# A change to a kernel

A Trainium2 kernel in Tile for eight cores. Each change is traced through the code before it is run; then its result is given, and at the end why.

## The inputs

From the reference program:

~~~python
D_MODEL = 1024
BATCH = 1
SEQ = 256
DEPTH = 1
A_HEADS = 8
A_HEAD_DIM = 64
A_WIDTH = A_HEADS * A_HEAD_DIM
MOBA_BLOCK = 256
MOBA_TOPK = 3
MOBA_QCHUNK = 128
M_HEADS = 4
M_HEAD_DIM = 128
M_WIDTH = M_HEADS * M_HEAD_DIM
M_CONV = 4
M_CHUNK = 64
N_EXPERTS = 32
TOP_K = 4
D_FF = 1024
SWIGLU_LIMIT = 7.0
SWIGLU_ALPHA = 1.702
MOE_BLOCK = 256
ROPE_THETA = 10000.0
EPS = 1e-6
NEG = -1e30
IN_SIZES = (A_WIDTH, A_WIDTH, A_WIDTH, M_WIDTH, M_WIDTH, M_WIDTH, M_WIDTH, M_HEADS, M_HEADS, D_MODEL, D_MODEL)
IN_SPLITS = tuple(sum(IN_SIZES[:i + 1]) for i in range(len(IN_SIZES) - 1))
IN_COLS = sum(IN_SIZES)
kernel_name = 'hybrid_moba_mlstm_moe_block'
_drawn_inputs = setup_float32
def setup_float32(seed: int = 0) -> dict:
    key = jax.random.key(0)
    ks = jax.random.split(key, 18)
    f32 = jnp.float32
    L = DEPTH
    def nrm(k, shape, scale):
        return jax.random.normal(k, shape, f32) * scale
    return {
        'x': nrm(ks[0], (BATCH, SEQ, D_MODEL), 1.0),
        'norm_mix_w': 1.0 + nrm(ks[1], (L, D_MODEL), 0.02),
        'w_in': nrm(ks[2], (L, D_MODEL, IN_COLS), D_MODEL ** -0.5),
        'm_conv_w': nrm(ks[3], (L, M_CONV, 2 * M_WIDTH), M_CONV ** -0.5),
        'm_conv_b': nrm(ks[4], (L, 2 * M_WIDTH), 0.01),
        'm_gate_bias': jnp.concatenate([nrm(ks[5], (L, M_HEADS), 0.1),
                                        3.0 + 3.0 * jax.random.uniform(ks[6], (L, M_HEADS), f32)], axis=-1),
        'm_head_norm_w': 1.0 + nrm(ks[7], (L, M_WIDTH), 0.02),
        'w_branch': nrm(ks[8], (L, A_WIDTH + M_WIDTH, D_MODEL), A_WIDTH ** -0.5),
        'w_out': nrm(ks[9], (L, D_MODEL, D_MODEL), D_MODEL ** -0.5),
        'norm_ffn_w': 1.0 + nrm(ks[10], (L, D_MODEL), 0.02),
        'w_router': nrm(ks[11], (L, D_MODEL, N_EXPERTS), D_MODEL ** -0.5),
        'b_router': nrm(ks[12], (L, N_EXPERTS), 0.01),
        'w_mlp1': nrm(ks[13], (L, N_EXPERTS, D_MODEL, 2 * D_FF), D_MODEL ** -0.5),
        'b_mlp1': nrm(ks[14], (L, N_EXPERTS, 2 * D_FF), 0.01),
        'w_mlp2': nrm(ks[15], (L, N_EXPERTS, D_FF, D_MODEL), D_FF ** -0.5),
        'b_mlp2': nrm(ks[16], (L, N_EXPERTS, D_MODEL), 0.01),
        'norm_final_w': 1.0 + nrm(ks[17], (D_MODEL,), 0.02),
    }
def setup_float32(seed=0):
    import zlib
    import numpy as np
    out = dict(_drawn_inputs(seed))
    spreads = {}
    factors = {'m_conv_b': 3.531,
     'm_head_norm_w': 2.82,
     'b_mlp1': 8.0,
     'b_mlp2': 8.0,
     'norm_final_w': 2.869}
    for name, (base, spread) in spreads.items():
        noise = np.random.default_rng([zlib.crc32(name.encode()), seed]).standard_normal(out[name].shape)
        drawn = base * np.exp(spread * noise) if base else spread * noise
        out[name] = __import__('jax').numpy.asarray(drawn.astype(out[name].dtype))
    for name, factor in factors.items():
        out[name] = (out[name] * factor).astype(out[name].dtype)
    return out
def setup_inputs():
    return {k: jnp.asarray(v).astype(jnp.bfloat16) for k, v in setup_float32(0).items()}
~~~

## The kernel

This version passes the check below. Parts that the changes do not touch are left out, as marked.

~~~python
import math
import numpy as np
import concourse.bass as bass
from concourse import mybir
from concourse.replica_groups import PhysicalAddress, get_dma_mask_from_physical, logical_to_physical_core_id
AXES = ("core_a", "core_b", "hbm")
GROUPS = [list(range(8))]
F32, BF, F16 = mybir.dt.float32, mybir.dt.bfloat16, mybir.dt.float16
I32, U32 = mybir.dt.int32, mybir.dt.uint32
ALU = mybir.AluOpType
ACT = mybir.ActivationFunctionType
AX = mybir.AxisListType
EPS = 1e-6
CAP = 64
DEPTH = 4
def input_shard_spec():
    return {
        "w_branch": (None, None, AXES),
        "w_out": (None, None, AXES),
        "w_router": (None, AXES, None),
        "w_mlp1": (None, AXES, None, None),
        "b_mlp1": (None, AXES, None),
        "w_mlp2": (None, AXES, None, None),
        "b_mlp2": (None, AXES, None),
    }
def _tables():
    inv = 10000.0 ** (-np.arange(0, 64, 2, dtype=np.float32) / 64)
    ang = np.arange(256, dtype=np.float32)[:, None] * inv[None, :]
    cs = np.zeros((128, 256), np.float16)
    cos, sin = np.cos(ang).T, np.sin(ang).T
    cs[0:32] = cs[32:64] = cos
    cs[64:96] = -sin
    cs[96:128] = sin
    return cs
def kernel(tc, ins, outs):
    nc = tc.nc
    V, S, G, T = nc.vector, nc.scalar, nc.gpsimd, nc.tensor
    x_d = ins["x"]
    w_in = ins["w_in"]
    w1_d, w2_d = ins["w_mlp1"], ins["w_mlp2"]
    cs_np = _tables()
    cs_d = nc.inline_tensor(cs_np, name="ropetab")
    S.preload_act_table_set("natural_log_exp_and_others")
    NB = 15
    wp = tc.alloc_tile_pool(name="wts", bufs=NB)
    cp = tc.alloc_tile_pool(name="cst", bufs=1)
    pp = tc.alloc_tile_pool(name="ps", bufs=8, space=bass.MemoryType.PSUM)
    mp = tc.alloc_tile_pool(name="mix", bufs=1)
    mx_pool = tc.alloc_tile_pool(name="mixa", bufs=1)
    def bank(name, dt=F32, parts=128):
        n = 512 if dt == F32 else 1024
        return pp.tile([128, n], dt, name=name, tag="b")
    nmr = mp.tile([128, 128], BF, name="nmr")
    V.memset(nmr[:], 0.0)
    S.dma_start(out=nmr[0:8, :], in_=ins["norm_mix_w"][0, :].rearrange("(k p) -> k p", p=128))
    x_sb = mx_pool.tile([128, 2, 1024], BF, name="x_sb")
    nc.sync.dma_start(out=x_sb[:, 0, :], in_=x_d[0, 0:128, :])
    S.dma_start(out=x_sb[:, 1, :], in_=x_d[0, 128:256, :])
    cs = mp.tile([128, 256], F16, name="cs")
    S.dma_start(out=cs[:], in_=cs_d[:, :])
    pid = nc.partition_id()
    half = pid % 2
    hm = pid // 2
    chunk_dmas = []
    SYNC = mybir.DependencyInfo(mybir.DependencyClass.Sync, mybir.DependencyReason.DATA)
    def bounded_by(d, n):
        if len(chunk_dmas) >= n:
            tc.add_manual_dep(d.ins, chunk_dmas[-n].ins.name, SYNC, reason="bounded load queue")
        chunk_dmas.append(d)
    gown = mp.tile([128, 8], BF, name="gown")
    nc.sync.dma_start(out=gown[:], in_=w_in[0, bass.ds(pid * 128, 128), 3584:3592])
    wreg = mp.tile([128, 8, 512], BF, name="wreg")
    for i in range(4):
        chunk_dmas.append(nc.sync.dma_start(
            out=wreg[:, 2 * i:2 * i + 2, :],
            in_=w_in[0, 256 * i:256 * i + 256, bass.ds(pid * 512, 512)].rearrange("(k p) c -> p k c", p=128)))
    wg = mp.tile([128, 8, 256], BF, name="wg")
    rowc = mp.tile([128, 128], BF, name="rowc")
    rows = cp.tile([128, 128], BF, name="rows")
    wu = cp.tile([128, 256], BF, name="wu")
# ... lines 81 to 84 left out
    epsc = cp.tile([128, 1], F32, name="epsc")
    V.memset(epsc[:], EPS)
    lc = cp.tile([128, 2], F32, name="lc")
    V.memset(lc[:, 0:1], 7.0)
    V.memset(lc[:, 1:2], 14.0)
    mhalf = cp.tile([128, 2], F32, name="mhalf")
    V.memset(mhalf[:], -0.5)
    one32 = cp.tile([128, 1], F32, name="one32")
    V.memset(one32[:], 1.0)
    def warm(n, w=2):
        b = bank("wm")
        for _ in range(n):
            T.matmul(b[:, 0:256 * w], lhsT=wu[:, 0:128], rhs=wu[:].unsqueeze(1).to_broadcast([128, w, 256]), start=True, stop=True)
    warm(12, 1)
    cw = ins["m_conv_w"]
    vi = mp.tile([128, 128], F32, name="vi")
    G.iota(vi[:], [[1, 128]], base=0, channel_multiplier=-1, allow_small_or_imprecise_dtypes=True)
    cb = mp.tile([1, 256], BF, name="cb")
    gb8 = mp.tile([128, 8], BF, name="gb8")
    for j in range(2):
        G.dma_start(out=rowc[4 * j:4 * j + 4, :], in_=cw[0, :, bass.ds(hm * 128 + 512 * j, 128)])
        G.dma_start(out=cb[:, 128 * j:128 * j + 128], in_=ins["m_conv_b"][0:1, bass.ds(hm * 128 + 512 * j, 128)])
    G.dma_start(out=gb8[:], in_=ins["m_gate_bias"][0, :].partition_broadcast(128))
    for i in range(2):
        bounded_by(nc.sync.dma_start(
            out=wg[:, 4 * i:4 * i + 4, :],
            in_=w_in[0, 512 * i:512 * i + 512, bass.ds(3592 + half * 1024 + hm * 256, 256)].rearrange("(k p) c -> p k c", p=128)), DEPTH)
    wb = mp.tile([128, 8, 128], BF, name="wb")
    for j in range(2):
        bounded_by(nc.sync.dma_start(out=wb[:, 4 * j:4 * j + 4, :], in_=ins["w_branch"][0, 512 * j:512 * j + 512, :].rearrange("(p r) c -> p r c", r=4)), DEPTH)
    wo = mp.tile([128, 8, 128], BF, name="wo")
    bounded_by(nc.sync.dma_start(out=wo[:], in_=ins["w_out"][0, :, :].rearrange("(p r) c -> p r c", r=8)), DEPTH + 2)
    quad = cp.tile([128, 128], F32, name="quad")
    iota64 = cp.tile([128, CAP], F16, name="iota64")
    G.iota(iota64[:], [[1, CAP]], base=0, channel_multiplier=0, allow_small_or_imprecise_dtypes=True)
    iota = iota64[:]
    xo = cp.tile([128, 2, 128], BF, name="xo")
    selt = cp.tile([128, 128], F16, name="selt")
    wf4 = cp.tile([128, 256], BF, name="wf4")
    wr = cp.tile([128, 32], BF, name="wr")
    brr = cp.tile([1, 32], BF, name="brr")
    ew = cp.tile([1, 8], F32, name="ew")
    ew_d = nc.inline_tensor(np.array([[1, 2, 4, 8, 16, 16, 16, 16]], np.float32), name="ewtab")
    own = cp.tile([128, 4], F32, name="own")
    own_d = nc.inline_tensor(np.arange(32, dtype=np.float32).reshape(8, 4), name="owntab")
    b2 = cp.tile([4, 1024], BF, name="b2")
    NL = len(chunk_dmas)
    def load_c(e, i, pool, bounded=True):
        t = pool.tile([128, 4096], BF, name="wt", tag="wt") if bounded else pool
# ... lines 134 to 158 left out
                bounded_by(d, DEPTH + 1 if n < 1 else DEPTH - 1 if n == 3 else DEPTH if n < 4 * NB - 4 else 2 * DEPTH if n < 4 * NB + 4 else 4 * DEPTH)
        return t
    order = [(e, i) for e in range(4) for i in range(6)]
    wch = {}
    for e, i in order[:NB]:
        wch[e, i] = load_c(e, i, wp)
    MS = tc.manual_schedule(engines={mybir.EngineType.PE, mybir.EngineType.Activation, mybir.EngineType.DVE, mybir.EngineType.SP})
    MS.__enter__()
    mean = mp.tile([128, 128], BF, name="mean")
    V.memset(mean[:], 1.0 / 128)
    ones32 = mp.tile([128, 128], F32, name="ones32")
    V.memset(ones32[:], 1.0)
    idf = cp.tile([128, 128], F16, name="idf")
    suf = cp.tile([128, 128], F16, name="suf")
    slf = mp.tile([128, 128], F16, name="slf")
    idb = cp.tile([128, 128], BF, name="idb")
    id16, su, sl = idf[:], suf[:], slf[:]
    V.tensor_scalar(idb[:], vi[:], 0.0, None, ALU.is_equal)
    V.tensor_scalar(id16, vi[:], 0.0, None, ALU.is_equal)
    V.tensor_scalar(su, vi[:], 0.5, None, ALU.is_ge)
    V.tensor_scalar(sl, vi[:], -0.5, None, ALU.is_lt)
    neg = mp.tile([128, 128], BF, name="neg")
    V.tensor_scalar(neg[:], su, -1e30, None, ALU.mult)
    def rsq(out, in_):
        ln = cp.tile(list(out.shape), F32, name="rsq_ln", tag=f"rsq{out.shape[1]}")
        S.activation(ln[:], in_, ACT.Ln, bias=epsc[0:out.shape[0], :])
        S.activation(out, ln[:], ACT.Exp, scale=-0.5)
    def rsq_pow(out, in_):
        G.tensor_tensor(out, in_, mhalf[:, 0:in_.shape[1]], ALU.pow)
    ss = mp.tile([128, 2], F32, name="ss")
    rr = mp.tile([128, 2], F32, name="rr")
    junk = mx_pool.tile([128, 1024], BF, name="junk")
    xnT = mp.tile([128, 8, 256], BF, name="xnT")
    coln = mp.tile([128, 8], F32, name="coln")
    colc = mp.tile([128, 8], F32, name="colc")
    diag = mp.tile([128, 8, 128], BF, name="diag")
    gbc = mp.tile([128, 2], F32, name="gbc")
    gw = mp.tile([128, 8, 2], BF, name="gw")
    diag32 = mp.tile([128, 2, 128], F32, name="diag32")
    rbc = mp.tile([128, 256], F32, name="rbc")
    SEL = mp.tile([128, 256], F16, name="SEL")
    for t in range(2):
        S.activation(junk[:], x_sb[:, t, :], ACT.Square, scale=1.0 / 32, accum_out=ss[:, t:t + 1])
    rsq(rr[:], ss[:])
    tps = {}
    gT = mp.tile([8, 128], BF, name="gT")
    gall = mp.tile([8, 8, 128], BF, name="gall")
    def flip_x(t, q):
        tp = bank("tp", BF)
        for k in range(4):
            T.transpose(tp[:, k * 128:(k + 1) * 128], x_sb[:, t, (4 * q + k) * 128:(4 * q + k + 1) * 128], idb[:])
        tps[t, q] = tp[:, 0:512].rearrange("p (k c) -> p k c", k=4)
    def evac_x(t, q):
        V.tensor_tensor(xnT[:, 4 * q:4 * q + 4, t * 128:(t + 1) * 128], tps[t, q],
                        coln[:, 4 * q:4 * q + 4].unsqueeze(2).to_broadcast([128, 4, 128]), ALU.mult)
    ncp = bank("ncp", BF)
    T.transpose(ncp[:, 0:128], nmr[:], idb[:])
    V.tensor_copy(coln[:], ncp[:, 0:8])
    for t in range(2):
        for q in range(2):
            flip_x(t, q)
    gtp = bank("gtp", BF)
    T.transpose(gtp[0:8, 0:128], gown[:], idb[:])
    S.copy(gT[:], gtp[0:8, 0:128])
    snd = mp.tile([128, 8, 256], F16, name="snd")
    rcv = mp.tile([128, 8, 256], F16, name="rcv")
    first = tc.collective(replica_groups=GROUPS, shared_outs=[gall[:], rcv[:]], sems=2)
    c = first.__enter__()
    inc = c.remote_dma_broadcast_einops(gall[:], gT[:], remote_sem=c.sems[0], repeat="R p f -> S p R f")
    c.wait_inc(c.sems[0], inc, acquire=[gall[:]])
    for q in range(2):
        for t in range(2):
            evac_x(t, q)
    for t in range(2):
        V.tensor_scalar(diag32[:, t, :], vi[:], 0.0, rr[:, t:t + 1], ALU.is_equal, ALU.mult)
    V.tensor_copy(xo[:], x_sb[:, :, bass.ds(pid * 128, 128)])
    mx_pool.release()
    lp = tc.alloc_tile_pool(name="mixb", bufs=1, reuse_waits="tile")
    def proj(out, lhs):
        for k in range(8):
            T.matmul(out, lhsT=lhs(k), rhs=xnT[:, k, :], start=k == 0, stop=k == 7)
    for at, lo, n in ((0, 0, 64), (64, 32, 32), (96, 0, 32), (192, 0, 64)):
        V.tensor_copy(SEL[:, at:at + n], idf[:, bass.ds(half * 64 + lo, n)])
    V.tensor_copy(SEL[:, 128:192], idf[:, bass.ds(64 - half * 64, 64)])
    fold = mp.tile([128, 128], F16, name="fold")
    V.tensor_copy(fold[:], id16)
    for q in range(2):
        o = fold[:, 64 - 64 * q:128 - 64 * q]
        V.tensor_tensor(o, o, id16[:, 64 * q:64 * q + 64], ALU.add)
    for j in range(2):
        V.tensor_copy(gbc[:, j:j + 1], gb8[:, bass.ds(hm + 4 * j, 1)])
    rp = bank("rp")
    pb = [bank(f"pb{b}") for b in range(4)]
    for kq in range(4):
        if kq == 2:
            for t in range(2):
                T.matmul(rp[:, t * 128:t * 128 + 128], lhsT=ones32[:], rhs=diag32[:, t, :], start=True, stop=True)
            S.copy(rbc[:], rp[:, 0:256])
            cc = bank("cc", BF)
            T.transpose(cc[:, 0:128], rowc[:], idb[:])
        for b in range(4):
            for k in (2 * kq, 2 * kq + 1):
                T.matmul(pb[b][:, 0:256], lhsT=wreg[:, k, 128 * b:128 * b + 128], rhs=xnT[:, k, :], start=k == 0, stop=k == 7)
    def taps(js):
        for j in js:
            V.tensor_scalar(diag[:, j, :], idb[:], colc[:, j:j + 1], None, ALU.mult)
    V.tensor_copy(colc[:], cc[:, 0:8])
    taps(range(4))
    for b in range(4):
        V.tensor_tensor(snd[:, 2 * b, :], pb[b][:, 0:256], rbc[:], ALU.mult)
        S.copy(snd[:, 2 * b + 1, :], snd[:, 2 * b, :])
    g8p = bank("g8p", BF)
    for k in range(8):
        T.transpose(g8p[:, 8 * k:8 * k + 8], gall[:, k, :], idb[0:8, 0:8])
    g8 = g8p[:, 0:64].rearrange("p (k c) -> p k c", k=8)
    for j in range(2):
        V.tensor_copy(gw[:, :, j:j + 1], g8[:, :, bass.ds(hm + 4 * j, 1)])
    inc = c.remote_dma_broadcast_einops(rcv[:], snd[:], remote_sem=c.sems[1], rearrange="R p S f -> S p R f")
    c.wait_inc(c.sems[1], inc, acquire=[rcv[:]])
    first.__exit__(None, None, None)
    def mt(name, n=256, dt=F32, parts=128):
        return lp.tile([parts, n], dt, name=name)
    G.dma_start(out=rows[80:81, 64:128], in_=ins["m_head_norm_w"][0:1, bass.ds(pid * 64, 64)])
    G.dma_start(out=rows[8:16, :], in_=ins["norm_ffn_w"][0, :].rearrange("(k p) -> k p", p=128))
    G.dma_start(out=rows[81:82, :], in_=ins["norm_ffn_w"][0:1, bass.ds(pid * 128, 128)])
    G.dma_start(out=rows[16:80, :], in_=ins["b_mlp1"][0, :, :].rearrange("e (b p) -> (e b) p", p=128))
    wfr = mp.tile([1, 1024], BF, name="wfr")
    G.dma_start(out=wfr[:], in_=ins["norm_final_w"][:].rearrange("(a b) -> a b", a=1))
    vj = mp.tile([128, 32], I32, name="vj")
    G.iota(vj[:], [[1, 32]], base=256, channel_multiplier=-2, allow_small_or_imprecise_dtypes=True)
    G.dma_start(out=wr[:], in_=ins["w_router"][0, :, :])
    G.dma_start(out=brr[:], in_=ins["b_router"][0:1, :])
    G.dma_start(out=ew[:], in_=ew_d[:, :])
    G.dma_start(out=own[:], in_=own_d[bass.ds(pid, 1), :].partition_broadcast(128))
    G.dma_start(out=b2[:], in_=ins["b_mlp2"][0, :, :])
    fz, iz = bank("gf")[:, 0:256], bank("gi")[:, 0:256]
    for j in range(2):
        proj((fz, iz)[j], lambda k: gw[:, k, 1 - j:2 - j].to_broadcast([128, 128]))
    cps = bank("cps", BF)
    T.transpose(cps[:, 0:128], rows[:], idb[:])
    ggp = bank("ggp")
    for j in range(2):
        proj(ggp[:, 256 * j:256 * j + 256], lambda k: wg[:, k, 128 * j:128 * j + 128])
    fa, fm, ac = mt("fa"), mt("fm"), mt("ac")
    fzs, izs = fm, ac
    fe = fl = fa
    V.tensor_tensor(fzs[:], fz, rbc[:], ALU.mult)
    S.activation(fa[:], fzs[:], ACT.Abs, bias=gbc[:, 1:2])
    S.activation(fe[:], fa[:], ACT.Exp, scale=-1.0)
    S.activation(fl[:], fe[:], ACT.Ln, bias=one32[:])
    S.preload_act_table_set("exp_and_others")
    ge = mt("ge", 512)
    ggf = ge
    mga = lp.tile([128, 8, 256], F16, name="mga")
    S.copy(ggf[:], ggp[:])
    gsd = mga[:, 0:2, :]
    grv = mga[:, 2, :]
    for j in range(2):
        G.tensor_tensor(gsd[:, j, :], ggf[:, 256 * j:256 * j + 256], rbc[:], ALU.mult)
    with tc.collective(replica_groups=GROUPS, shared_outs=[grv], sems=2) as c:
        passed = c.remote_sem_update_broadcast(c.sems[1]).ins
        for arm in tc.SwitchCoreId([mybir.EngineType.Pool]):
            node = arm.node_id_4
            me, peer = [logical_to_physical_core_id(q, node, trn_type="TRN2") for q in (arm.logical, arm.logical ^ 1)]
            to = PhysicalAddress.from_phys(peer, node_id=node)
            free = get_dma_mask_from_physical(me, peer)
            mask = sum(1 << q for q in [q for q in range(16) if free >> q & 1][:8])
            c.remote_dma(grv, gsd[:, 1 - arm.logical % 2, :], remote_sem=c.sems[0], pid=to.pnc, routing_id=to.rid, dma_engine_mask=mask)
        c.wait_inc(c.sems[0], 8, acquire=[grv])
        c.wait_inc(c.sems[1], passed.remote_sem_inc(), acquire=[grv])
    taps(range(4, 8))
    V.tensor_scalar(fm[:], fzs[:], gbc[:, 1:2], 0.0, ALU.add, ALU.min)
    V.tensor_tensor(izs[:], iz, rbc[:], ALU.mult)
    bc, mc = mt("bc"), mt("mc")
    V.tensor_tensor_scan(bc[:], fm[:], fl[:], 0.0, ALU.add, ALU.subtract)
    V.scalar_tensor_tensor(ac[:], izs[:], gbc[:, 0:1], bc[:], ALU.add, ALU.subtract)
    V.tensor_tensor_scan(mc[:], ac[:], ac[:], 0.0, ALU.max, ALU.max)
    acol = mt("acol", 2)
    aj = mt("aj", 128)
    for t in range(2):
        V.scalar_tensor_tensor(aj[:], id16, 1.0, ac[:, t * 128:(t + 1) * 128], ALU.mult, ALU.mult, accum_out=acol[:, t:t + 1])
    tq, tk, kk = mt("tq", 256, F16), mt("tk", 256, F16), mt("kk", 256, F16)
    mx = mt("mx", 256)
    for t in range(2):
        V.scalar_tensor_tensor(mx[:, t * 128:(t + 1) * 128], sl, 1e30, mc[:, t * 128:(t + 1) * 128], ALU.mult, ALU.add)
    en = mt("en")
    bm = dd = en
    V.tensor_tensor(bm[:], bc[:], mc[:], ALU.add)
    wt = mt("wt_", 384)
    cols = cp.tile([128, 128], F32, name="cols")
    V.tensor_copy(cols[:], cps[:, 0:128])
    z = bank("z")
    for j in range(2):
        lo, hi = j * 256, j * 256 + 256
        T.matmul(z[:, lo:hi], lhsT=cb[0:1, j * 128:(j + 1) * 128], rhs=ones[0:1, :], start=True, stop=False)
        for sh in range(4):
            T.matmul(z[:, lo + sh:hi], lhsT=diag[:, j * 4 + 3 - sh, :], rhs=rcv[:, 3 + j, 0:256 - sh], start=False, stop=sh == 3)
    qk = bank("qk")
    for j in range(2):
        T.matmul(qk[:, 256 * j:256 * j + 256], lhsT=SEL[:, 0:128], rhs=rcv[:, j, :], start=True, stop=True)
    op_ = bank("op_")
    T.matmul(op_[64:128, 0:256], lhsT=SEL[:, 0:64], rhs=rcv[:, 6, :], start=True, stop=True, tile_position=(0, 64))
    ze = mt("ze", 512)
    zq = mt("zq", 512, F16)
    S.activation(ze[:], z[:], ACT.Tanh, scale=0.5)
    oe = mt("oe")
    ohf = oe[64:128, :]
    S.activation(ohf, op_[64:128, 0:256], ACT.Tanh, scale=0.5)
    S.activation(wt[:, 0:128], mx[:, 0:128], ACT.Exp, bias=acol[:, 0:1], scale=-1.0)
    S.activation(wt[:, 128:256], mc[:, 128:256], ACT.Exp, bias=acol[:, 0:1], scale=-1.0)
    S.activation(wt[:, 256:384], mx[:, 128:256], ACT.Exp, bias=acol[:, 1:2], scale=-1.0)
    S.activation(en[:], bm[:], ACT.Exp, scale=-1.0)
    V.tensor_tensor(tk[:], qk[:, 256:512], cs[:], ALU.mult)
    V.scalar_tensor_tensor(zq[:], ze[:], 1.0, z[:], ALU.add, ALU.mult)
    V.tensor_tensor(tq[:], qk[:, 0:256], cs[:], ALU.mult)
    vp = bank("vp")
    v_sb = lp.tile([128, 2, 192], F16, name="v_sb")
    for t in range(2):
        for r, lo, n, at in ((2, 0, 64, 0), (5, 128, 128, 64)):
            T.matmul(vp[:, t * 192 + at:t * 192 + at + n], lhsT=rcv[:, r, t * 128:(t + 1) * 128], rhs=SEL[:, lo:lo + n], start=True, stop=True)
    S.copy(v_sb[:], vp[:, 0:384].rearrange("p (t c) -> p t c", t=2))
    kkp = bank("kkp")
    T.matmul(kkp[:, 0:256], lhsT=fold[:], rhs=tk[:], start=True, stop=True)
    S.copy(kk[:], kkp[:, 0:256])
    sp = bank("sp")
    T.matmul(sp[:, 0:256], lhsT=zq[:, 256:384], rhs=zq[:, 0:256], start=True, stop=True)
    T.matmul(sp[:, 256:384], lhsT=zq[:, 384:512], rhs=zq[:, 128:256], start=True, stop=True)
    cw_t = mt("cw_t", 384, F16)
    V.scalar_tensor_tensor(cw_t[:], sp[:, 0:384], 0.25 * 128.0 ** -0.5, wt[:], ALU.mult, ALU.mult)
    sc = bank("sc")
    T.matmul(sc[:, 0:128], lhsT=idb[:], rhs=neg[:], start=True, stop=False)
    T.matmul(sc[:, 256:384], lhsT=idb[:], rhs=neg[:], start=False, stop=False)
    T.matmul(sc[:, 0:128], lhsT=tq[:, 0:128], rhs=kk[:, 0:128], start=False, stop=False)
    T.matmul(sc[:, 128:256], lhsT=tq[:, 128:256], rhs=kk[:, 0:128], start=False, stop=False)
    T.matmul(sc[:, 256:384], lhsT=tq[:, 128:256], rhs=kk[:, 128:256], start=False, stop=True)
    den, num = bank("den")[:, 0:256], bank("num")[:, 0:256]
    T.matmul(num, lhsT=v_sb[:, 0, 64:192], rhs=cw_t[:, 0:256], start=True, stop=False)
    T.matmul(num[:, 128:256], lhsT=v_sb[:, 1, 64:192], rhs=cw_t[:, 256:384], start=False, stop=True)
    T.matmul(den, lhsT=ones[:, 0:128], rhs=cw_t[:, 0:256], start=True, stop=False)
    T.matmul(den[:, 128:256], lhsT=ones[:, 0:128], rhs=cw_t[:, 256:384], start=False, stop=True)
    smx, snb, sm, srs = mt("smx", 2), mt("snb", 2), mt("sm", 2), mt("srs", 2)
    pe, pn = mt("pe", 384), mt("pn", 384, F16)
    ysnd = lp.tile([128, 256], F16, name="ysnd")
    hsq, hr, hg = mt("hsq", 256, BF), mt("hr"), mt("hg")
    pT = mt("pT", 384, F16)
    wq4 = lp.tile([128, 1], F32, name="wq4")
    V.tensor_scalar(wq4[64:128, :], cols[64:128, 80:81], 0.25, None, ALU.mult)
    V.tensor_scalar(ohf, ohf, 1.0, wq4[64:128, :], ALU.add, ALU.mult)
    S.activation(hsq[:], num, ACT.Square)
    V.tensor_reduce(smx[:, 0:1], sc[:, 0:128], AX.X, ALU.max)
    V.tensor_reduce(smx[:, 1:2], sc[:, 128:384], AX.X, ALU.max)
    V.tensor_scalar(snb[:], smx[:], -0.125, None, ALU.mult)
    V.scalar_tensor_tensor(dd[:], den, -1.0, en[:], ALU.mult, ALU.max)
    V.tensor_tensor(dd[:], dd[:], den, ALU.max)
    S.activation(pe[:, 0:128], sc[:, 0:128], ACT.Exp, bias=snb[:, 0:1], scale=0.125, accum_out=sm[:, 0:1])
    S.activation(pe[:, 128:384], sc[:, 128:384], ACT.Exp, bias=snb[:, 1:2], scale=0.125, accum_out=sm[:, 1:2])
    S.activation(dd[:], dd[:], ACT.Square, scale=math.sqrt(EPS))
    S.preload_act_table_set("natural_log_exp_and_others")
    msp = bank("msp")
    T.matmul(msp[:, 0:256], lhsT=mean[:], rhs=hsq[:], start=True, stop=True)
    V.tensor_tensor(hg[64:128, :], num[64:128, :], ohf, ALU.mult)
    V.reciprocal(srs[:], sm[:])
    V.tensor_scalar(pn[:, 0:128], pe[:, 0:128], srs[:, 0:1], None, ALU.mult)
    V.tensor_scalar(pn[:, 128:384], pe[:, 128:384], srs[:, 1:2], None, ALU.mult)
    V.tensor_tensor(hr[:], dd[:], msp[:, 0:256], ALU.add)
    ptp = bank("ptp", F16)
    for j in range(3):
        T.transpose(ptp[:, j * 128:(j + 1) * 128], pn[:, j * 128:(j + 1) * 128], id16)
    V.tensor_copy(pT[:], ptp[:, 0:384])
    S.activation(hr[:], hr[:], ACT.Ln)
    S.activation(hr[:], hr[:], ACT.Exp, scale=-0.5)
    yap = bank("yap")
    T.matmul(yap[0:64, 0:256], lhsT=v_sb[:, 0, 0:64], rhs=pT[:, 0:256], start=True, stop=False)
    T.matmul(yap[0:64, 128:256], lhsT=v_sb[:, 1, 0:64], rhs=pT[:, 256:384], start=False, stop=True)
    S.mul(ysnd[0:64, :], yap[0:64, 0:256], 0.5)
    V.tensor_tensor(ysnd[64:128, :], hg[64:128, :], hr[64:128, :], ALU.mult)
    gd = ge
    yall = lp.tile([128, 8, 256], F16, name="yall")
    def gather(dst, src, **kw):
        with tc.collective(replica_groups=GROUPS, shared_outs=[dst], sems=1) as c:
            inc = c.remote_dma_broadcast_einops(dst, src, remote_sem=c.sems[0], **kw)
            c.wait_inc(c.sems[0], inc, acquire=[dst])
    hb = [yall[:, 4 * j:4 * j + 4, :] for j in range(2)]
    with tc.collective(replica_groups=GROUPS, shared_outs=hb, sems=2) as c:
        incs = [c.remote_dma_broadcast_einops(hb[j], ysnd[64 * j:64 * j + 64, :], remote_sem=c.sems[j], repeat="R (i j) f -> S (R i) j f", sizes={"j": 4}) for j in range(2)]
        for j in range(2):
            c.wait_inc(c.sems[j], incs[j], acquire=[hb[j]])
    S.preload_act_table_set("exp_and_others")
    gv = ge[:].rearrange("p (j c) -> p j c", j=2)
    S.activation(gv[:, bass.ds(half, 1), :], gsd[:, bass.ds(half, 1), :], ACT.Tanh, scale=0.5)
    S.activation(gv[:, bass.ds(1 - half, 1), :], grv.unsqueeze(1), ACT.Tanh, scale=0.5)
    xops = bank("xops", BF)
    for t in range(2):
        T.transpose(xops[:, t * 128:(t + 1) * 128], xo[:, t, :], idb[:])
    xoT = mp.tile([128, 256], BF, name="xoT")
    V.tensor_copy(xoT[:], xops[:, 0:256])
    wrs = cp.tile([128, 32], F32, name="wrs")
    V.tensor_scalar(wrs[:], wr[:], cols[:, 81:82], None, ALU.mult)
    brp = bank("brp")
    T.matmul(brp[:, 0:32], lhsT=ones[0:1, 0:128], rhs=brr[:], start=True, stop=True)
    wfp = bank("wfp")
    for j in range(4):
        T.matmul(wfp[32 * j:32 * j + 32, 0:256], lhsT=ones[0:1, 0:32], rhs=wfr[0:1, 256 * j:256 * j + 256], start=True, stop=True, tile_position=(0, 32 * j))
    S.copy(wf4[:], wfp[:, 0:256])
    br = cp.tile([128, 32], F32, name="br")
    V.tensor_copy(br[:], brp[:, 0:32])
    pa, pm = bank("pa"), bank("pm")
    for j, o in enumerate((pa, pm)):
        for r in range(4):
            T.matmul(o[:, 0:256], lhsT=wb[:, 4 * j + r, :], rhs=yall[:, 4 * j + r, :], start=r == 0, stop=r == 3)
    m1, m2, mg = fm, bc, mt("mg", 256, F16)
    V.scalar_tensor_tensor(m1[:], gd[:, 0:256], 1.0, pa[:, 0:256], ALU.add, ALU.mult)
    V.scalar_tensor_tensor(m2[:], gd[:, 256:512], 1.0, pm[:, 0:256], ALU.add, ALU.mult)
    V.tensor_tensor(mg[:], m1[:], m2[:], ALU.add)
    gather(mga[:], mg[:], repeat="R (i j) f -> S (R i) j f", sizes={"j": 8})
    warm(34, 1)
    hTp = bank("hTp")
    for r in range(8):
        T.matmul(hTp[:, 0:256], lhsT=wo[:, r, :], rhs=mga[:, r, :], start=r == 0, stop=r == 7)
    hT = mc
    V.tensor_tensor(hT[:], hTp[:, 0:256], xoT[:], ALU.add)
    hop = [bank("hop0"), bank("hop1")]
    pay = lp.tile([128, 194], F32, name="pay")
    payf = pay[:, 128:194]
    payh = pay[:, 0:128].bitcast(F16)
    hj = ac
    for t in range(2):
        T.matmul(hop[t][:, 0:128], lhsT=idb[:], rhs=xo[:, t, :], start=True, stop=False)
        for r in range(8):
            T.matmul(hop[t][:, 0:128], lhsT=mga[:, r, t * 128:(t + 1) * 128], rhs=wo[:, r, :], start=False, stop=r == 7)
    up = bank("up")
    for t in range(2):
        T.matmul(up[:, t * 32:(t + 1) * 32], lhsT=hT[:, t * 128:(t + 1) * 128], rhs=wrs[:], start=True, stop=True)
    warm(50, 1)
    S.activation(hj[:, 0:128], hop[0][:, 0:128], ACT.Square, scale=1.0 / 32, accum_out=payf[:, 64:65])
    V.tensor_copy(payh[:, 128:256], hop[1][:, 0:128])
    S.copy(payh[:, 0:128], hop[0][:, 0:128])
    V.tensor_copy(payf[:, 0:64], up[:, 0:64])
    S.activation(hj[:, 128:256], hop[1][:, 0:128], ACT.Square, scale=1.0 / 32, accum_out=payf[:, 65:66])
    at = mt("at", 2)
    V.tensor_scalar(vj[:], vj[:], 31, None, ALU.bitwise_and)
# ... lines 500 to 506 left out
    pall = cp.tile([128, 8, 194], F32, name="pall")
# ... lines 508 to 511 left out
    ep = tc.alloc_tile_pool(name="moe", bufs=1)
    NB2 = 3
    wq = tc.alloc_tile_pool(name="wts2", bufs=NB2, reuse_waits="tile")
    for e, i in order[NB:NB + 1]:
        wch[e, i] = load_c(e, i, wq)
    def et(name, n, dt=F32, **kw):
        return ep.tile([128, n], dt, name=name, **kw)
# ... lines 519 to 523 left out
    lg = ep.tile([128, 2, 32], F32, name="lg")
    tv = ep.tile([128, 2, 8], F32, name="tv")
    ti = ep.tile([128, 2, 8], U32, name="ti")
# ... lines 527 to 532 left out
    gsub = ep.tile([128, 2, 4], F32, name="gsub")
    V.tensor_tensor(gsub[:], tv[:, :, 0:4], tv[:, :, 0:1].to_broadcast([128, 2, 4]), ALU.subtract)
    gex = ep.tile([128, 2, 4], F32, name="gex")
    S.activation(gex[:], gsub[:], ACT.Exp)
    eq = ep.tile([128, 2, 4, 4], F32, name="eq")
    V.tensor_tensor(
        eq[:], ti[:, :, 0:4].unsqueeze(2).to_broadcast([128, 2, 4, 4]),
        own[:].unsqueeze(1).unsqueeze(3).to_broadcast([128, 2, 4, 4]), ALU.is_equal)
    mskh = ep.tile([128, 8], F16, name="mskh")
    with nc.allow_low_precision("zero-one mask"):
        V.tensor_reduce(mskh[:], eq[:].rearrange("p t e j -> p (t e) j"), AX.X, ALU.add)
    pos = bank("pos")
# ... lines 545 to 549 left out
    pm_ = ep.tile([128, 8], F32, name="pm_")
    V.tensor_scalar(pm_[:], mskh[:], -1024.0, 1024.0, ALU.mult, ALU.add)
    posm = ep.tile([128, 8], F32, name="posm")
    V.tensor_tensor(posm[:], pos[:, 0:8], pm_[:], ALU.add)
    posb = [posm]
    for blk in range(1, 4):
        pb_ = ep.tile([128, 8], F32, name=f"posb{blk}")
        G.tensor_scalar(pb_[:], posm[:], float(-CAP * blk), None, ALU.add)
        posb.append(pb_)
    def onehot0():
        P = ep.tile([128, 2, 4, CAP], F16, name="P", tag="P4")
        oh = ep.tile([128, 2, 4, CAP], F16, name="oh", tag="oh4")
        for t in range(2):
            V.tensor_tensor(oh[:, t], iota.unsqueeze(1).to_broadcast([128, 4, CAP]),
                            posm[:, t * 4:t * 4 + 4].unsqueeze(2).to_broadcast([128, 4, CAP]), ALU.is_equal)
        S.mul(P[:, 0], oh[:, 0], r2[:, 0:1])
        V.tensor_scalar(P[:, 1], oh[:, 1], r2[:, 1:2], None, ALU.mult)
        return oh, P
    def onehot(es, blk):
        ne = len(es)
        P = ep.tile([128, 2, ne, CAP], F16, name="P", tag=f"P{ne}")
        oh = ep.tile([128, 2, ne, CAP], F16, name="oh", tag=f"oh{ne}")
        shp = [128, ne, CAP]
        for t in range(2):
            pc = posb[blk][:, t * 4 + es[0]:t * 4 + es[0] + ne].unsqueeze(2).to_broadcast(shp)
            V.tensor_tensor(oh[:, t], iota.unsqueeze(1).to_broadcast(shp), pc, ALU.is_equal)
            V.tensor_scalar(P[:, t], oh[:, t], r2[:, t:t + 1], None, ALU.mult)
        return oh, P
    evac = []
    def pick(P, ne, mid=None):
        xg = ep.tile([128, 8, ne * CAP], F16, name="xg", tag=f"xg{ne}")
        per = 2 if ne == 4 else 8
        for k0 in range(0, 8, per):
# ... lines 583 to 588 left out
            if k0 & per:
                for k in range(per):
                    S.mul(xg[:, k0 + k, :], bv[:, k, :], cols[:, 8 + k0 + k:9 + k0 + k])
            else:
                evac.append(V.tensor_tensor(xg[:, k0:k0 + per, :], bv, cols[:, 8 + k0:8 + k0 + per].unsqueeze(2).to_broadcast([128, per, ne * CAP]), ALU.mult))
            if mid is not None and k0 == per:
                mid()
        return xg
    def gated(oh, es):
        ne = len(es)
        Pg = ep.tile([128, 2, ne, 2, CAP], BF, name="Pg", tag=f"Pg{ne}")
        for t in range(2):
            gc = gow[:, t * 4 + es[0]:t * 4 + es[0] + ne].unsqueeze(2).to_broadcast([128, ne, CAP])
            for d in range(2):
                V.tensor_tensor(Pg[:, t, :, d, :], oh[:, t], gc, ALU.mult)
        return Pg
    def flip(oh, es, pgt=None, Pg=None):
# ... lines 606 to 608 left out
        if pgt is None:
            pgt = ep.tile([128, ne, 256], BF, name="pgt", tag=f"pgt{ne}", bufs=2)
        pb = bank("pgp", BF)
        for i in range(ne):
            for t in range(2):
                o = i * 256 + t * 128
                T.transpose(pb[:, o:o + 128], Pg[:, t, i, :, :], idb[:])
        S.copy(pgt[:], pb[:, 0:ne * 256])
        return pgt
    cth, cs2 = ep.tile([1, 4], F32, name="cth"), ep.tile([1, 2], F32, name="cs2")
    for i in range(2):
        V.scalar_tensor_tensor(cth[:], pos[0:1, 8:12], CAP * (1 + i) + 0.5, ew[:, 4 * i:4 * i + 4], ALU.is_ge, ALU.mult, accum_out=cs2[:, i:i + 1])
    case = ep.tile([1, 1], I32, name="case")
    V.tensor_scalar(case[:], cs2[:, 0:1], cs2[:, 1:2], 16.0, ALU.add, ALU.min)
    engs = [mybir.EngineType.PE, mybir.EngineType.Activation, mybir.EngineType.DVE, mybir.EngineType.SP]
    idx = {}
    def look():
        cv = nc.values_load(case[0:1, 0:1], engines=engs, min_val=0, max_val=16)
        idx.update({e: cv for e in engs})
        tc.switch_hint({e: cv for e in engs[:3]}, 17, label="moe")
# ... lines 629 to 636 left out
    ggt = ep.tile([128, 2, 4], F32, name="ggt")
    V.tensor_tensor(ggt[:], gex[:], grc[:].unsqueeze(2).to_broadcast([128, 2, 4]), ALU.mult)
    geq = ep.tile([128, 2, 4, 4], F32, name="geq")
# ... lines 640 to 642 left out
    gob = ep.tile([128, 8], BF, name="gob")
    V.tensor_copy(gob[:], gow[:])
    def gate_mm(hb, b, k, w, rhs, start, stop):
        T.matmul(hb[b // 8][:, (b % 8) * CAP:(b % 8 + 1) * CAP], lhsT=w[k // 2][:, k % 2, b * 128:(b + 1) * 128],
                 rhs=rhs, start=start and b % 8 == 0, stop=stop and b % 8 == 7)
    def bias(e, lo, n):
        c = 16 + e * 16 + lo
        return cols[:, c:c + n].unsqueeze(2).to_broadcast([128, n, CAP])
    def mlp1(e, xg, col, w, a=None):
        return swiglu(e, up_mm(xg, col, w), a)
    def up_mm(xg, col, w):
        hb = [bank("hg_"), bank("hl_")]
        for b0 in (0, 8):
            for k in range(8):
                for b in range(b0, b0 + 8):
                    gate_mm(hb, b, k, w, xg[:, k, col:col + CAP], k == 0, k == 7)
        return hb
    def swiglu(e, hb, a=None):
        return glu(*halves(e, hb), a)
    def halves(e, hb, store=None):
        if store is None:
            g = ep.tile([128, 8, CAP], F16, name="g", tag="g")[:]
            l = ep.tile([128, 8, CAP], F16, name="l", tag="l")[:]
            gx = ep.tile([128, 8, CAP], F32, name="gx", tag="gx")[:]
# ... lines 667 to 670 left out
        V.tensor_scalar(g, g, 7.0, None, ALU.min)
        S.activation(gx, g, ACT.Tanh, scale=0.851)
        V.tensor_tensor(l, hv[1], bias(e, 8, 8), ALU.add)
        return g, l, gx
    ORDER = mybir.DependencyInfo(mybir.DependencyClass.NoSync, mybir.DependencyReason.SCHED_ONLY)
    def glu(g, l, gx, a=None, after=None):
        if a is None:
            a = ep.tile([128, 8, CAP], F16, name="a", tag="a", bufs=2)
        ops = [V.tensor_scalar(l, l, 7.0, -7.0, ALU.min, ALU.max)]
        ops.append(V.scalar_tensor_tensor(g, gx, 1.0, g, ALU.add, ALU.mult))
        if after is not None:
            for o in ops:
                tc.add_manual_dep(o.ins, after.ins.name, ORDER, reason="dispatch first")
        V.scalar_tensor_tensor(a[:], l, 1.0, g, ALU.add, ALU.mult)
        return a
    def mlp2(e, a, w, ye=None):
        return halve(down_mm(a, w), ye)
    def down_mm(a, w):
        yb = bank("yb")
        for k in range(8):
            for h in range(2):
                T.matmul(yb[h * 64:h * 64 + 64, :], lhsT=a[:, k, :], rhs=w(k, h),
                         start=k == 0, stop=k == 7, tile_position=(0, 64 * h))
        return yb
    def halve(yb, ye=None):
        if ye is None:
            ye = ep.tile([128, 512], BF, name="ye", tag="ye", bufs=2)
        S.mul(ye[:], yb[:], 0.5)
        return ye
    pgt4 = ep.tile([128, 4, 256], BF, name="pgt4")
# ... lines 701 to 703 left out
    gts = ep.tile([4, 256], BF, name="gts")
    def gate_rows():
        gt = bank("gt", BF)
        for t in range(2):
            T.transpose(gt[0:4, t * 128:t * 128 + 128], gob[:, 4 * t:4 * t + 4], idb[:])
        S.copy(gts[:], gt[0:4, 0:256])
    def gated_bias():
        for i in range(4):
            T.matmul(yp[i][:], lhsT=gts[:, i // 2::2], rhs=b2[:, i % 2 * 512:i % 2 * 512 + 512], start=True, stop=False)
    ylast = ep.tile([128, 512], BF, name="ylast")
    def scatter(ye, pg, i, last=False):
        for t in range(2):
            for h in range(2):
                T.matmul(yp[t * 2 + h][:], lhsT=pg[h * 64:h * 64 + 64, i, t::2], rhs=ye[h * 64:h * 64 + 64, :],
                         start=False, stop=last and h == 1, tile_position=(64 * h, 0))
    def w1(wc, e):
        return [wc[e, i] for i in range(4)]
    def w2(wc, e):
        if e < 3:
            return lambda k, h: wc[e, 4 + k // 4][:, k % 4, h * 512:h * 512 + 512]
        return lambda k, h: wc[e, 4 + h][:, k, :]
# ... lines 725 to 728 left out
    fall = ep.tile([128, 8, 256], BF, name="fall")
# ... lines 730 to 732 left out
    a2 = ep.tile([128, 8, CAP], F16, name="a2")
    ye0 = mlp2(0, a0, w2(wch, 0))
    yex = ep.tile([128, 512], BF, name="yex")
    pgx = ep.tile([128, 1, 256], BF, name="pgx")
    MS.__exit__(None, None, None)
    for arm in tc.Switch(idx, 17, hint="moe"):
        blocks = [1 + (arm >> e & 1) if arm < 16 else 4 for e in range(4)]
        jobs = [(e, blk) for e in range(4) for blk in range(1, blocks[e])] + [(2, 0)]
        wc = dict(wch)
        def more():
            for e, i in order[NB + NB2:]:
                wc[e, i] = load_c(e, i, wch[0, i], bounded=False)
        def stage1(e, blk, pgt=None, first=False):
            if blk == 0:
                return e, mlp1(e, xg, e * CAP, w1(wc, e), a2), None, e
            oh_, P_ = hot if first else onehot([e], blk)
            pg_ = gated(oh_, [e])
            xg_ = pick(P_, 1)
            pgt_ = flip(oh_, [e], pgt, pg_)
            if first:
                scatter(ye0, pgt4, 0)
                a1.append(glu(*h1, after=evac[-1]))
            return e, mlp1(e, xg_, 0, w1(wc, e)), pgt_, 0
        def retire(e, a, pg, i):
            ye = mlp2(e, a, w2(wc, e), yex if pg is pgx else None)
            if pg is not pgx:
                scatter(ye, pg, i)
        hot = onehot([jobs[0][0]], jobs[0][1]) if len(jobs) > 1 else None
        gated_bias()
        if hot is None:
            S.copy(pgx[:], pgt4[:, 1:2, :])
            st = (1, glu(*h1), pgx, 0)
            scatter(ye0, pgt4, 0)
# ... lines 766 to 783 left out
    PIECES = ((0, 512), (512, 256), (768, 256))
    ysb = [ep.tile([128, 2 * n], BF, name=f"ysb{c}") for c, n in PIECES]
    yrc = [ep.tile([128, 2 * n], BF, name=f"yrc{c}") for c, n in PIECES]
    MS = tc.manual_schedule(engines={mybir.EngineType.PE, mybir.EngineType.Activation, mybir.EngineType.DVE})
# ... lines 788 to 790 left out
    ysp = [ep.tile([128, 512], BF, name=f"ysp{t}") for t in range(2)]
    alast = ep.tile([128, 8, CAP], F16, name="alast")
# ... lines 793 to 797 left out
    def up3(b0, k):
        for b in range(b0, b0 + 8):
            o = hg3[:, b * CAP:(b + 1) * CAP] if b < 8 else hl3[(b - 8) // 4][:, b % 4 * CAP:(b % 4 + 1) * CAP]
            T.matmul(o, lhsT=w3[k // 2][:, k % 2, b * 128:(b + 1) * 128], rhs=xg[:, k, 3 * CAP:4 * CAP],
                     start=False, stop=k == 7 and b in (7, 11, 15))
    for k in range(6):
        up3(0, k)
        if k == 0:
            scatter(ylast, pgt4, 2, last=True)
            V.tensor_copy(ysp[0][:], yp[1][:])
            S.copy(ysp[1][:], yp[3][:])
        up3(8, k)
        if k > 4:
# ... lines 811 to 814 left out
    g3 = ep.tile([128, 8, CAP], F16, name="g", tag="g")
    t3 = ep.tile([128, 8, CAP], F32, name="gx", tag="gx")
    l3 = [ep.tile([128, 4, CAP], F32, name=f"l3{i}") for i in range(2)]
# ... lines 818 to 820 left out
    for q in HALF:
        V.tensor_scalar(g3[:, q], hv3[:, q], 7.0, None, ALU.min)
        S.activation(t3[:, q], g3[:, q], ACT.Tanh, scale=0.851)
    S.activation(l3[0][:], lv3[1], ACT.Relu, bias=lc[:, 0:1], scale=-1.0)
    S.activation(l3[0][:], l3[0][:], ACT.Relu, bias=lc[:, 1:2], scale=-1.0)
    V.scalar_tensor_tensor(g3[:, la], t3[:, la], 1.0, g3[:, la], ALU.add, ALU.mult)
    V.scalar_tensor_tensor(g3[:, lb], t3[:, lb], 1.0, g3[:, lb], ALU.add, ALU.mult)
# ... lines 828 to 836 left out
    def second(c, n, ks):
        if c not in yt:
            yt[c] = bank("yt")
        w, o = wl[c // 512], c % 512
        for k in ks:
            h = k % 2
            T.matmul(yt[c][h * 64:h * 64 + 64, 0:n], lhsT=alast[:, k, :], rhs=w[:, k, o:o + n],
                     start=k < 2, stop=k >= 6, tile_position=(0, 64 * h))
        if ks[-1] == 7:
            ye = ep.tile([128, n], BF, name=f"yt{c}")
            S.mul(ye[:], yt[c][:, 0:n], 0.5)
            return ye
    def base(c, n, o, shared):
        for t in range(2):
            T.matmul(o[t], lhsT=idb[:], rhs=ysp[t][:, c - 512:c - 512 + n], start=not (shared and t), stop=False)
    def third(ys, ye, shared=False):
        for t in range(2):
            T.matmul(ys[t], lhsT=pgt4[:, 3, t::2], rhs=ye[:], start=False, stop=bool(t) or not shared)
# ... lines 855 to 875 left out
    V.tensor_copy(dC[:, 0, :], oC[0])
    S.copy(dC[:, 1, :], oC[1])
    S.preload_act_table_set("natural_log_exp_and_others")
    with tc.collective(replica_groups=GROUPS, shared_outs=[r[:] for r in yrc], sems=3) as c:
        incs = [c.remote_dma_broadcast_einops(r[:], y[:], remote_sem=q, rearrange="R (S i) f -> S (R i) f") for r, y, q in zip(yrc, ysb, c.sems)]
        for r, q, v in zip(yrc, c.sems, incs):
            c.wait_inc(q, v, acquire=[r[:]])
    for (c, n), r in zip(PIECES, yrc):
        for t in range(2):
# ... lines 885 to 888 left out
    fj, fss, fr = et("fj", 256), et("fss", 1), et("fr", 1)
    S.activation(fj[:], yb[:, 0:256], ACT.Square, scale=1.0 / 32, accum_out=fss[:])
    fsp = bank("fsp")
    T.matmul(fsp[:, 0:1], lhsT=quad[:], rhs=fss[:], start=True, stop=True)
# ... lines 893 to 895 left out
    fo = ep.tile([128, 256], BF, name="fo")
    V.tensor_scalar(fo[:], fw[:], fr[:], None, ALU.mult)
    hs = [slice(a, b) for a, b in ((0, 16), (16, 32), (32, 64), (64, 96), (96, 112), (112, 128))]
    with tc.collective(replica_groups=GROUPS, shared_outs=[fall[p] for p in hs], sems=6) as c:
        incs = [c.remote_dma_broadcast_einops(fall[p], fo[p], remote_sem=q, repeat="R p f -> S p R f") for p, q in zip(hs, c.sems)]
        for p, q, v in zip(hs, c.sems, incs):
            c.wait_inc(q, v, acquire=[fall[p]])
    ov_ = outs[0][0, :, :].rearrange("(r q) (j c) -> j q r c", r=8, j=4)
    for n, p in enumerate(hs):
# ... lines 905 to 912 left out
~~~

## The check

Each version is built for the chip and then run in the instruction-level simulator with its race detector on. The run must end, and the outputs must be finite and agree with the reference within bounds. A version can fail by a data race, a semaphore race, a deadlock, NaN or inf, wrong values, a read of memory that it has not written, or a refusal by the build. The simulator fills memory that was never written with NaN and refuses most reads of bytes that still belong to an earlier tile. Tile gives a tile its slot at its first write; tiles of one tag take their slots in the order in which the code first writes them, while other ready work may be reordered; a deadlock over slots is found when the kernel is built.

## Change 1, to the kernel above

~~~diff
--- before.py
+++ after.py
@@ -264,15 +264,16 @@
             V.tensor_scalar(diag[:, j, :], idb[:], colc[:, j:j + 1], None, ALU.mult)
     V.tensor_copy(colc[:], cc[:, 0:8])
     taps(range(4))
-    for b in range(4):
-        V.tensor_tensor(snd[:, 2 * b, :], pb[b][:, 0:256], rbc[:], ALU.mult)
-        S.copy(snd[:, 2 * b + 1, :], snd[:, 2 * b, :])
     g8p = bank("g8p", BF)
     for k in range(8):
         T.transpose(g8p[:, 8 * k:8 * k + 8], gall[:, k, :], idb[0:8, 0:8])
     g8 = g8p[:, 0:64].rearrange("p (k c) -> p k c", k=8)
-    for j in range(2):
-        V.tensor_copy(gw[:, :, j:j + 1], g8[:, :, bass.ds(hm + 4 * j, 1)])
+    for b in range(4):
+        if b == 3:
+            for j in range(2):
+                V.tensor_copy(gw[:, :, j:j + 1], g8[:, :, bass.ds(hm + 4 * j, 1)])
+        V.tensor_tensor(snd[:, 2 * b, :], pb[b][:, 0:256], rbc[:], ALU.mult)
+        S.copy(snd[:, 2 * b + 1, :], snd[:, 2 * b, :])
     inc = c.remote_dma_broadcast_einops(rcv[:], snd[:], remote_sem=c.sems[1], rearrange="R p S f -> S p R f")
     c.wait_inc(c.sems[1], inc, acquire=[rcv[:]])
     first.__exit__(None, None, None)
@@ -297,8 +298,9 @@
     cps = bank("cps", BF)
     T.transpose(cps[:, 0:128], rows[:], idb[:])
     ggp = bank("ggp")
-    for j in range(2):
+    def gproj(j):
         proj(ggp[:, 256 * j:256 * j + 256], lambda k: wg[:, k, 128 * j:128 * j + 128])
+    gproj(0)
     fa, fm, ac = mt("fa"), mt("fm"), mt("ac")
     fzs, izs = fm, ac
     fe = fl = fa
@@ -310,22 +312,6 @@
     ge = mt("ge", 512)
     ggf = ge
     mga = lp.tile([128, 8, 256], F16, name="mga")
-    S.copy(ggf[:], ggp[:])
-    gsd = mga[:, 0:2, :]
-    grv = mga[:, 2, :]
-    for j in range(2):
-        G.tensor_tensor(gsd[:, j, :], ggf[:, 256 * j:256 * j + 256], rbc[:], ALU.mult)
-    with tc.collective(replica_groups=GROUPS, shared_outs=[grv], sems=2) as c:
-        passed = c.remote_sem_update_broadcast(c.sems[1]).ins
-        for arm in tc.SwitchCoreId([mybir.EngineType.Pool]):
-            node = arm.node_id_4
-            me, peer = [logical_to_physical_core_id(q, node, trn_type="TRN2") for q in (arm.logical, arm.logical ^ 1)]
-            to = PhysicalAddress.from_phys(peer, node_id=node)
-            free = get_dma_mask_from_physical(me, peer)
-            mask = sum(1 << q for q in [q for q in range(16) if free >> q & 1][:8])
-            c.remote_dma(grv, gsd[:, 1 - arm.logical % 2, :], remote_sem=c.sems[0], pid=to.pnc, routing_id=to.rid, dma_engine_mask=mask)
-        c.wait_inc(c.sems[0], 8, acquire=[grv])
-        c.wait_inc(c.sems[1], passed.remote_sem_inc(), acquire=[grv])
     taps(range(4, 8))
     V.tensor_scalar(fm[:], fzs[:], gbc[:, 1:2], 0.0, ALU.add, ALU.min)
     V.tensor_tensor(izs[:], iz, rbc[:], ALU.mult)
@@ -343,10 +329,8 @@
         V.scalar_tensor_tensor(mx[:, t * 128:(t + 1) * 128], sl, 1e30, mc[:, t * 128:(t + 1) * 128], ALU.mult, ALU.add)
     en = mt("en")
     bm = dd = en
-    V.tensor_tensor(bm[:], bc[:], mc[:], ALU.add)
     wt = mt("wt_", 384)
     cols = cp.tile([128, 128], F32, name="cols")
-    V.tensor_copy(cols[:], cps[:, 0:128])
     z = bank("z")
     for j in range(2):
         lo, hi = j * 256, j * 256 + 256
@@ -370,6 +354,7 @@
     S.activation(en[:], bm[:], ACT.Exp, scale=-1.0)
     V.tensor_tensor(tk[:], qk[:, 256:512], cs[:], ALU.mult)
     V.scalar_tensor_tensor(zq[:], ze[:], 1.0, z[:], ALU.add, ALU.mult)
+    V.tensor_tensor(bm[:], bc[:], mc[:], ALU.add)
     V.tensor_tensor(tq[:], qk[:, 0:256], cs[:], ALU.mult)
     vp = bank("vp")
     v_sb = lp.tile([128, 2, 192], F16, name="v_sb")
@@ -379,12 +364,30 @@
     S.copy(v_sb[:], vp[:, 0:384].rearrange("p (t c) -> p t c", t=2))
     kkp = bank("kkp")
     T.matmul(kkp[:, 0:256], lhsT=fold[:], rhs=tk[:], start=True, stop=True)
+    gproj(1)
     S.copy(kk[:], kkp[:, 0:256])
     sp = bank("sp")
     T.matmul(sp[:, 0:256], lhsT=zq[:, 256:384], rhs=zq[:, 0:256], start=True, stop=True)
     T.matmul(sp[:, 256:384], lhsT=zq[:, 384:512], rhs=zq[:, 128:256], start=True, stop=True)
     cw_t = mt("cw_t", 384, F16)
     V.scalar_tensor_tensor(cw_t[:], sp[:, 0:384], 0.25 * 128.0 ** -0.5, wt[:], ALU.mult, ALU.mult)
+    V.tensor_copy(cols[:], cps[:, 0:128])
+    S.copy(ggf[:], ggp[:])
+    gsd = mga[:, 0:2, :]
+    grv = mga[:, 2, :]
+    for j in range(2):
+        G.tensor_tensor(gsd[:, j, :], ggf[:, 256 * j:256 * j + 256], rbc[:], ALU.mult)
+    with tc.collective(replica_groups=GROUPS, shared_outs=[grv], sems=2) as c:
+        passed = c.remote_sem_update_broadcast(c.sems[1]).ins
+        for arm in tc.SwitchCoreId([mybir.EngineType.Pool]):
+            node = arm.node_id_4
+            me, peer = [logical_to_physical_core_id(q, node, trn_type="TRN2") for q in (arm.logical, arm.logical ^ 1)]
+            to = PhysicalAddress.from_phys(peer, node_id=node)
+            free = get_dma_mask_from_physical(me, peer)
+            mask = sum(1 << q for q in [q for q in range(16) if free >> q & 1][:8])
+            c.remote_dma(grv, gsd[:, 1 - arm.logical % 2, :], remote_sem=c.sems[0], pid=to.pnc, routing_id=to.rid, dma_engine_mask=mask)
+        c.wait_inc(c.sems[0], 8, acquire=[grv])
+        c.wait_inc(c.sems[1], passed.remote_sem_inc(), acquire=[grv])
     sc = bank("sc")
     T.matmul(sc[:, 0:128], lhsT=idb[:], rhs=neg[:], start=True, stop=False)
     T.matmul(sc[:, 256:384], lhsT=idb[:], rhs=neg[:], start=False, stop=False)
~~~

### Trace

1. The hunks, in order.
 - Hunk 1: the `g8p` transposes go ahead of the `snd` loop. The two `gw` copies run inside it at `b == 3`. Touched: banks `g8p` and `pb`, tiles `gw` and `snd`.
 - Hunk 2: the `ggp` projection becomes `gproj(j)`, and only `gproj(0)` is called there.
 - Hunk 3: `S.copy(ggf...)`, `gsd`, `grv` and the pair collective (two semaphores) leave this place.
 - Hunk 4: the writes of `bm` (tile `en`) and of `cols` leave this place.
 - Hunk 5: the `bm` write returns between `zq` and `tq`.
 - Hunk 6: `gproj(1)` goes after the `kkp` matmul. The `cols` copy, `ggf` copy, `gsd` products and collective follow `cw_t`.

2. Hunk 1: can the DVE wait for `g8p` block the cores? The transposes read `gall`, closed by `c.wait_inc(c.sems[0], inc, acquire=[gall[:]])`. That broadcast sends `gT`, written by `S.copy(gT[:], gtp[0:8, 0:128])`, which needs nothing from `snd`. Each core can send `gT` first, so no cycle arises. All four `snd` pairs are still written before the second broadcast: b=0 fills rows 0 and 1, b=2 rows 4 and 5, b=3 rows 6 and 7. `gw` is complete before the `gf` and `gi` projections.

3. Bank count for hunk 1. First writes run `wm, ncp, tp x4, gtp, rp, pb0..pb3, cc, g8p`, numbered 0 to 13. When `g8p` (13) is first written, at most six of the 8 slots are still held (`pb0..pb3`, `rp`, `cc`); the last `tp` (5) was evacuated by `evac_x` much earlier. This closes.

4. Bank count for hunks 2 and 6. First writes run `gf, gi, cps, ggp, z, qk, op_, vp, kkp, sp, sc, den, num`.
 - `kkp` follows `gf`, read by the `fzs` product. `sp` follows `gi`, read by the `izs` product. Both stand earlier on DVE.
 - Should `sc` follow `cps`, now read after `cw_t`: of the banks `cw_t` needs only `sp`, issued on PE before `sc`.
 - `den` follows `ggp`, read by `S.copy(ggf[:], ggp[:])`, which needs `gproj(1)`, also before `den` on PE.
 The most held at once is eight: `cps, ggp, z, qk, op_, vp, kkp, sp`. It is tight, but no cycle exists.

5. Does the later `gproj(1)` damage half 0 of `ggp`? Its k=0 matmul has `start=True`. The Trainium skill's PSUM page says such a matmul clears the has_written bits of the bank's quadrants and not the data. Half 0 has already had k=7 and is never accumulated again. Matmuls in between use other banks. Columns 256:512 then overwrite and accumulate over k=0..7. This closes.

6. The moved collective: `ggf` is written before the Pool products, which are written before `remote_dma`. The first reads of `gsd` and `grv` are the two Tanh lines after the `yall` collective, below the new place. The remote data wait of 8 and the `passed` wait moved with the block. `gsd` and `grv` have no reader between the old and new places. `cols` is first read by `wq4`, below its new write. These close.

7. The `bm` move: who writes `en` before its first read? The declaration is `bm = dd = en`, one tile. The kept line `S.activation(en[:], bm[:], ACT.Exp, scale=-1.0)` stands above `V.tensor_tensor(tk[:], ...)`. The changed file then has `zq`, and only after it `V.tensor_tensor(bm[:], bc[:], mc[:], ALU.add)`. The order became: ACT reads and writes `en`, then DVE writes `en`.

8. Could dependency tracking restore the old order? Dependencies follow the accesses as traced: the activation comes first, so the DVE add is ordered behind it by write-after-read and write-after-write. Both queues are also held to code order by `manual_schedule`. The 256 fp32 columns read by the activation therefore have no earlier write under that tile. The tile gets its slot at the activation's own output write, and the input holds either unwritten bytes or those of the released `mixa` tiles.

9. What would follow: the add overwrites `en` with `bc+mc`, without the exponential. `dd` then takes the max of that against the denominator, so values would be wrong as well. The read of unwritten bytes comes before this.

10. Forecast: the bank, semaphore and collective moves close. The `en` read before its only producer is certain on every schedule and is met first, as a read of memory never written. A report as NaN is a smaller possibility, and wrong values would come later still. The check is expected to fail at the Exp on `bm`.

Verdict before the run: it reads memory that it has not written, or goes out of bounds (chance of passing: 2 in 100).

### Result

The version read memory that it had not written, or went out of bounds.

~~~text
concourse.bass_interp.WorkerFailure: Worker process crashed during simulation: 1 (exit code 1), 2 (exit code 1), 3 (exit code 1), 4 (exit code 1), 5 (exit code 1), 6 (exit code 1), 7 (exit code 1), 8 (exit code 1)
Worker 1 raised RuntimeError: Attempt to read data for sbuf tensor en_494 (id: 89) accessed memory that's uninitialized
(The other workers' errors are in this exception's `raised`, and on stderr.)
~~~

## Trying a fix

Steps 7 and 8 found this fault. The message's `en_494` is the tile `en`, alias `bm`, and its read is the Exp's input; worker 1 and the seven others fail alike. The repair must put the Exp below the moved add, so the add keeps its later place on DVE.

~~~diff
--- before.py
+++ after.py
@@ -352,8 +352,8 @@
     S.activation(wt[:, 128:256], mc[:, 128:256], ACT.Exp, bias=acol[:, 0:1], scale=-1.0)
     S.activation(wt[:, 256:384], mx[:, 128:256], ACT.Exp, bias=acol[:, 1:2], scale=-1.0)
-    S.activation(en[:], bm[:], ACT.Exp, scale=-1.0)
     V.tensor_tensor(tk[:], qk[:, 256:512], cs[:], ALU.mult)
     V.scalar_tensor_tensor(zq[:], ze[:], 1.0, z[:], ALU.add, ALU.mult)
     V.tensor_tensor(bm[:], bc[:], mc[:], ALU.add)
+    S.activation(en[:], bm[:], ACT.Exp, scale=-1.0)
     V.tensor_tensor(tq[:], qk[:, 0:256], cs[:], ALU.mult)
     vp = bank("vp")
~~~

DVE now writes all 256 columns of `en` before ACT reads them, and `dd` reads the exponential afterwards. The Exp waits on ACT for `zq` and the add, but `zq` needs only `z` and the earlier `ze`, so no cycle arises; the `v_sb` and `kk` copies only follow it. No tile or bank is added. The remaining risk is a second fault in the moved collective or in the tight bank order, which the first stop hid. Chance of passing: 88 in 100.

The patched version passed the check.

The run bears out the repair, which cures the fault; the patched version was not run on a chip. The `v_sb` and `kk` copies now stand on ACT behind an Exp that waits for the later add. "fail alike" is unproven: the message prints worker 1's error alone. "must" is too strong: moving the add back above the Exp would also feed it, but would undo that part of the change.

## Why change 1 failed

The checker refused this read of unwritten bytes, as the message shows. Before the change, the add on DVE stood above the Exp, so it filled the tile that `bm = dd = en` names three times, and the dependency traced from it held the Exp back. The change put the add below the Exp, which then read the tile before anything had written it.

A chip would be harmed: by the code, `dd` would take its maximum from `bc + mc` without the exponential. That was not run.

The trace in hindsight. The forecast was right, and steps 7 and 8 decided it. Step 3 lists `rp` before `pb0..pb3`, which is false: `rp` is first written at `kq == 2`, after all four `pb` banks. Its result stands, since `g8p` is still number 13 and every `tp` is evacuated before it. Step 4 puts `den` before `num`, which is also false: the first matmul into `num` stands before the first into `den`. So `sc`, `num` and `den` need not follow `cps` or `ggp`: `z`, which `zq` reads earlier, is free when `sc` is first written, and `cw_t`, which `num` and `den` read, comes after the last reads of `qk` and `op_`. No cycle arises from either correction. Step 4 also lists eight banks held at once, which is false: the first matmul into `sp` reads `zq`, whose making is the last read of `z`, so `z` is no longer held when `sp` is first written. Step 6 calls the two Tanh lines the first reads of `gsd`, but `remote_dma` reads it first; that read moved with the block, below the products. Step 8 guessed at what the slot held before; the message says only uninitialized. The verdict rests on none of these points. The patched version keeps the moved `gproj(1)`, collective and `cols` copy, so its pass settles the doubts closed in steps 2 to 6 for the simulator only.

To carry over. When a write is moved down past other instructions, list every read of the value that it writes, under each alias of the tile, and check that none now stands above the write; the tracked dependencies follow the new order and do not restore the old one.
